# A change to a kernel

A Trainium2 kernel in Tile. Each change is traced through the code before it is run; then its result is given, and at the end why.

## The reference

~~~python
import math
import jax, jax.numpy as jnp
from jax import lax
import numpy as np
D_MODEL = 1024
BATCH = 1
SEQ = 4096
DEPTH = 1
D_MIX = D_MODEL
D_ATTN = D_MIX // 2
D_POOL = D_MIX - D_ATTN
HEAD_DIM = 64
N_Q_HEADS = D_ATTN // HEAD_DIM
N_KV_HEADS = 2
Q_PER_KV = N_Q_HEADS // N_KV_HEADS
D_KV = N_KV_HEADS * HEAD_DIM
WINDOW = 128
BLOCK = 128
N_BUCKETS = 32
MAX_DISTANCE = 128
POOL_WINDOWS = (2, 4, 8, 16)
N_POOL_GROUPS = len(POOL_WINDOWS)
POOL_GROUP = D_POOL // N_POOL_GROUPS
D_IN = 2 * D_ATTN + 2 * D_KV + 2 * D_POOL
EPS = 1e-6
NEG = -1e30
kernel_name = "hymba_bidir_swa_pool_hybrid"
def rmsnorm(x, g):
    xf = x.astype(jnp.float32)
    y = xf * lax.rsqrt(jnp.mean(xf * xf, axis=-1, keepdims=True) + EPS)
    return (y * g.astype(jnp.float32)).astype(x.dtype)
def t5_bucket(rel):
    nb = N_BUCKETS // 2
    max_exact = nb // 2
    ret = jnp.where(rel > 0, nb, 0)
    n = jnp.abs(rel)
    nf = jnp.maximum(n, 1).astype(jnp.float32)
    large = max_exact + (jnp.log(nf / max_exact) / math.log(MAX_DISTANCE / max_exact)
                         * (nb - max_exact)).astype(jnp.int32)
    large = jnp.minimum(large, nb - 1)
    return ret + jnp.where(n < max_exact, n, large)
def banded_attention(q, k, v, rel_bias, sink):
    B, S = q.shape[0], q.shape[1]
    nb = S // BLOCK
    qb = q.reshape(B, nb, BLOCK, N_KV_HEADS, Q_PER_KV, HEAD_DIM)
    pad = ((0, 0), (BLOCK, BLOCK), (0, 0), (0, 0))
    kp = jnp.pad(k, pad).reshape(B, nb + 2, BLOCK, N_KV_HEADS, HEAD_DIM)
    vp = jnp.pad(v, pad).reshape(B, nb + 2, BLOCK, N_KV_HEADS, HEAD_DIM)
    kw = jnp.concatenate([kp[:, :-2], kp[:, 1:-1], kp[:, 2:]], axis=2)
    vw = jnp.concatenate([vp[:, :-2], vp[:, 1:-1], vp[:, 2:]], axis=2)
    scale = HEAD_DIM ** -0.5
    s = jnp.einsum('bnqkgd,bnskd->bnkgqs', qb, kw).astype(jnp.float32) * scale
    qi = jnp.arange(BLOCK)[:, None]
    kj = jnp.arange(3 * BLOCK)[None, :]
    rel = (kj - BLOCK) - qi
    bias = rel_bias.astype(jnp.float32)[t5_bucket(rel)]
    bias = jnp.transpose(bias, (2, 0, 1)).reshape(N_KV_HEADS, Q_PER_KV, BLOCK, 3 * BLOCK)
    key_pos = jnp.arange(nb)[:, None] * BLOCK - BLOCK + jnp.arange(3 * BLOCK)[None, :]
    valid = (jnp.abs(rel) <= WINDOW)[None] & ((key_pos >= 0) & (key_pos < S))[:, None, :]
    s = jnp.where(valid[None, :, None, None], s + bias[None, None], NEG)
    sk = sink.astype(jnp.float32).reshape(1, 1, N_KV_HEADS, Q_PER_KV, 1, 1)
    m = jnp.maximum(jnp.max(s, axis=-1, keepdims=True), sk)
    p = jnp.exp(s - m)
    p = p / (jnp.sum(p, axis=-1, keepdims=True) + jnp.exp(sk - m))
    o = jnp.einsum('bnkgqs,bnskd->bnqkgd', p.astype(v.dtype), vw)
    return o.reshape(B, S, N_Q_HEADS * HEAD_DIM)
def multiscale_pool(u, pool_w, pool_scale):
    B, S, _ = u.shape
    uf = u.astype(jnp.float32)
    c = jnp.concatenate([jnp.zeros((B, 1, D_POOL), jnp.float32), jnp.cumsum(uf, axis=1)], axis=1)
    t = jnp.arange(S)
    outs = []
    for gi, w in enumerate(POOL_WINDOWS):
        left = w // 2
        right = w - 1 - left
        lo = jnp.maximum(t - left, 0)
        hi = jnp.minimum(t + right + 1, S)
        sl = slice(gi * POOL_GROUP, (gi + 1) * POOL_GROUP)
        cg = c[..., sl]
        mean = (cg[:, hi] - cg[:, lo]) / (hi - lo).astype(jnp.float32)[None, :, None]
        outs.append(mean - uf[..., sl])
    y = jnp.stack(outs, axis=2)
    y = jnp.einsum('bsgc,gcd->bsgd', y, pool_w.astype(jnp.float32)).reshape(B, S, D_POOL)
    return (y * pool_scale.astype(jnp.float32)).astype(u.dtype)
def setup_inputs(seed: int = 0) -> dict:
    key = jax.random.key(seed)
    ks = jax.random.split(key, 10)
    f32 = jnp.float32
    x = jax.random.normal(ks[0], (BATCH, SEQ, D_MODEL), f32)
    pre_norm_g = 1.0 + 0.05 * jax.random.normal(ks[1], (DEPTH, D_MODEL), f32)
    w_in = jax.random.normal(ks[2], (DEPTH, D_MODEL, D_IN), f32) * D_MODEL ** -0.5
    rel_bias = 0.5 * jax.random.normal(ks[3], (N_BUCKETS, N_Q_HEADS), f32)
    attn_sink = 0.5 * jax.random.normal(ks[4], (DEPTH, N_Q_HEADS), f32)
    pool_w = jax.random.normal(ks[5], (DEPTH, N_POOL_GROUPS, POOL_GROUP, POOL_GROUP), f32) * POOL_GROUP ** -0.5
    pool_scale = 1.0 + 0.1 * jax.random.normal(ks[6], (DEPTH, D_POOL), f32)
    w_out = jax.random.normal(ks[7], (DEPTH, D_MIX, D_MODEL), f32) * D_MIX ** -0.5
    post_norm_g = 1.0 + 0.05 * jax.random.normal(ks[8], (DEPTH, D_MODEL), f32)
    return {"x": x, "pre_norm_g": pre_norm_g, "w_in": w_in, "rel_bias": rel_bias,
            "attn_sink": attn_sink, "pool_w": pool_w, "pool_scale": pool_scale,
            "w_out": w_out, "post_norm_g": post_norm_g}
def reference(x, pre_norm_g, w_in, rel_bias, attn_sink, pool_w, pool_scale, w_out, post_norm_g):
    B, S, _ = x.shape
    splits = [D_ATTN, D_ATTN + D_KV, D_ATTN + 2 * D_KV,
              2 * D_ATTN + 2 * D_KV, 2 * D_ATTN + 2 * D_KV + D_POOL]
    for l in range(DEPTH):
        h = rmsnorm(x, pre_norm_g[l])
        proj = jnp.einsum('bsd,de->bse', h, w_in[l])
        q, k, v, g_a, u_p, g_p = jnp.split(proj, splits, axis=-1)
        q = q.reshape(B, S, N_Q_HEADS, HEAD_DIM)
        k = k.reshape(B, S, N_KV_HEADS, HEAD_DIM)
        v = v.reshape(B, S, N_KV_HEADS, HEAD_DIM)
        a = banded_attention(q, k, v, rel_bias, attn_sink[l]) * jax.nn.silu(g_a)
        p = multiscale_pool(u_p, pool_w[l], pool_scale[l]) * jax.nn.silu(g_p)
        mixed = jnp.einsum('bse,ed->bsd', jnp.concatenate([a, p], axis=-1), w_out[l])
        x = x + rmsnorm(mixed, post_norm_g[l])
    return x
_drawn_inputs = setup_inputs
def setup_inputs(seed=0):
    import zlib
    import numpy as np
    out = dict(_drawn_inputs(seed))
    spreads = {}
    factors = {'attn_sink': 8.0}
    for name, (base, spread) in spreads.items():
        noise = np.random.default_rng([zlib.crc32(name.encode()), seed]).standard_normal(out[name].shape)
        drawn = base * np.exp(spread * noise) if base else spread * noise
        out[name] = __import__('jax').numpy.asarray(drawn.astype(out[name].dtype))
    for name, factor in factors.items():
        out[name] = (out[name] * factor).astype(out[name].dtype)
    return out
~~~

## The kernel

This version passes the check below. Parts that the changes do not touch are left out, as marked.

~~~python
from contextlib import ExitStack
import numpy as np
import concourse.bass as bass
import concourse.tile as tile
from concourse import mybir
from concourse._compat import with_exitstack
F32 = mybir.dt.float32
F16 = mybir.dt.float16
BF16 = mybir.dt.bfloat16
I32 = mybir.dt.int32
AF = mybir.ActivationFunctionType
ALU = mybir.AluOpType
PSUM = bass.MemoryType.PSUM
DRAM = bass.MemoryType.DRAM
P = 128
S = 4096
D = 1024
# ... lines 18 to 20 left out
NB = S // P
# ... lines 22 to 30 left out
B_K, B_V, B_Q = 0, 1, 2
SB = 12
O11, O12, O21, O22, OT1, OT2, OT4, OT3 = range(8)
HK = KT // 2
UT = 2 * P
NU = S // UT
# ... lines 37 to 44 left out
class Steps:
# ... lines 46 to 67 left out
    def run(self):
        n_steps = len(self.steps)
        users = [[] for _ in range(n_steps)]
        open_deps = []
        for n, s in enumerate(self.steps):
# ... lines 73 to 84 left out
        while left:
            best = None
            for e, ns in waiting.items():
                if ns:
                    t = max(free[e], min(ready[n] for n in ns))
                    if best is None or t < best[0]:
# ... lines 91 to 96 left out
            _, us, _, _, _, _, dma = self.steps[n]
# ... lines 98 to 109 left out
        self.begun, self.end = begun, max(free.values())
        for n in sorted(range(n_steps), key=lambda n: (begun[n], n)):
            _, _, _, fn, args, _, _ = self.steps[n]
            fn(*args)
@with_exitstack
def hybrid_layer(ctx: ExitStack, tc, io, out):
    nc = tc.nc
    ctx.enter_context(nc.allow_low_precision("float16 pairs that carry a float32"))
    const = ctx.enter_context(tc.tile_pool(name="const", bufs=1))
    comm = ctx.enter_context(tc.tile_pool(name="comm", bufs=2))
    dram = ctx.enter_context(tc.tile_pool(name="dram", bufs=1, space=DRAM))
    gemm = ctx.enter_context(tc.tile_pool(name="gemm", bufs=1, space=PSUM))
# ... lines 122 to 136 left out
    gaf = const.tile([P, 1], F32, name="gaf")
# ... lines 138 to 152 left out
    x_scr = dram.tile([NU, P, 2, 2, HK, UT], F16, name="x_scr")
    yp_scr = dram.tile([NB, P, 4, P], F32, name="yp_scr")
    ga_scr = dram.tile([NB, P, 4, P], F32, name="ga_scr")
# ... lines 156 to 177 left out
    with ExitStack() as actx:
# ... lines 179 to 208 left out
        for q, places in ((GP, (4, 5, 6, 7, 6, 3, 20, 2)), (UU, (12, 13, 14, 15, 14, 11, 0, 10)),
                          (GA, (16, 17, 18, 19, 18, 8, 1, 9))):
            for op, i in enumerate(places):
# ... lines 212 to 243 left out
        def t_scalar(eng, out, in0, s1, op0, s2=None, op1=None):
            if op1 is None:
# ... lines 246 to 255 left out
        def square(m, i, src):
# ... lines 257 to 265 left out
        x_blk = [io["x"][b * P : (b + 1) * P, :] for b in range(NB)]
# ... lines 267 to 275 left out
        def tok(u):
            return slice(u * UT, u * UT + UT)
# ... lines 278 to 298 left out
        def gain_scale():
            m2 = comm.tile([P, 1], F32, name="m2", tag="m2")
            V.tensor_reduce(out=m2, in_=bc.pop("g"), axis=mybir.AxisListType.X, op=ALU.max)
# ... lines 302 to 314 left out
        def first_sum():
            bc["s"] = spread_tile(2, 1)
            for i in range(2):
                nc.tensor.matmul(
                    bc["s"][:, i : i + 1], xsq[:, 3, 0, i * P : (i + 1) * P], onesf[:, 0:1],
                    start=(i == 0), stop=True, skip_group_check=True,
                )
        def first_eps():
            t_scalar(V, ssq[0][:, 0:2], bc.pop("s"), EPS, ALU.add)
# ... lines 324 to 327 left out
        def spread(m, i):
            nc.tensor.matmul(
                bc[m][:, i * P : (i + 1) * P], rs4[:, i : i + 1].to_broadcast([P, P]), ident,
                start=True, stop=True, skip_group_check=True,
# ... lines 332 to 340 left out
        def norm(m, c, b, ts=slice(0, T)):
# ... lines 342 to 347 left out
        def b_out(m, c, v, u=None):
            x = xb[m % 2][:, :, :, v, c, :]
            return x.rearrange("p u b t -> p b u t") if u is None else x[:, u]
        def b_in(m, c, u=None):
            n = n_view(m, c)
            return n.rearrange("p b (u t) -> p b u t", u=2) if u is None else n[:, :, tok(u)]
# ... lines 354 to 378 left out
        do("POOL", 0.8, -3, first_root, slice(0, 2), r=["mhalf", "ssq0"], w=["rs0"])
        for i, t, k in ((2, xn1, "xn"), (3, NT[:, 2 * D : 3 * D], "ts")):
            ld(-2.5 + 0.1 * i, t, x_blk[i], 0.5, w=[k])
            do("ACT", 1.3, 14 + 0.1 * i, square, 0, i, t, w=[k, f"ssq0.{i}"])
        do("POOL", 1.0, -3, root, 0, slice(2, 4), r=["mhalf", "ssq0.2", "ssq0.3"], w=["rs1"])
# ... lines 384 to 417 left out
        def w_norm(z, group, i, n, b):
            if i == 0:
                n2_t[group] = psa.tile([P, n, P], F32, name=f"n2{group}", tag=f"n2{b}")
            for k in range(KT):
                nc.tensor.matmul(
                    n2_t[group][:, i], ones16, sqt[z][:, k * P : (k + 1) * P], start=(k == 0),
                    stop=(k == KT - 1), skip_group_check=True,
                )
        def w_scale(group, cols):
            scale_pow(sw[:, cols], n2_t.pop(group), 1e-20, W_SCALE)
# ... lines 428 to 431 left out
        def norms(keys, last, views, reads, group, cols):
            n, b = len(views), turn("n2")
            for i, (key, view, r) in enumerate(zip(keys, views, reads)):
# ... lines 435 to 438 left out
            do("DVE", 1.5, last, w_scale, group, cols, r=["gs"], w=[f"n2{b}", f"sw{group}"])
# ... lines 440 to 456 left out
        def plain_weights(q, scales, groups, keys):
            for i, op in enumerate((A11, A12, A21, A22)):
                pair(q, op, i, scales[i // 2], keys[i], groups[i // 2])
        def sum_weights(q, scale, group, key, step, eng, again=False):
# ... lines 461 to 466 left out
            if again:
                for n, op in enumerate((A11, A12, A22)):
# ... lines 469 to 479 left out
        norms([5, 5], 5, [tile_view(GP, i) for i in (0, 1)], [tile_keys(GP, i) for i in (0, 1)],
              "ga", slice(0, 2))
        norms([13, 13], 13, [tile_view(GP, i) for i in (2, 3)], [tile_keys(GP, i) for i in (2, 3)],
              "gb", slice(2, 4))
        def gp_gates():
            w_gates(cg0, slice(0, 4))
        def gp_flags():
# ... lines 487 to 491 left out
            w_gates(cg[:, 0:4], slice(0, 4))
# ... lines 493 to 495 left out
        plain_weights(GP, (sw[:, 0:1], sw[:, 2:3]), ("ga", "gb"), (9.5, 12.5, 16.0, 17.0))
        bank_t = {}
        y_n = [0]
        def bank(name, tag):
            if tag == "v":
                return psa.tile([P, 2, 2 * P], F32, name=name, tag="v")
            return gemm.tile([P, 2, 2 * P], F32, name=name, tag=f"acc{tag}")
        def mult(b, q, op, x, first, last, ks=range(HK)):
            for k in ks:
                for s in range(2):
                    for wv, xv in ((0, 0), (1, 0), (0, 1)):
                        nc.tensor.matmul(
                            b[:, s], wq[:, slot[q, op], wv, s, k, :], x[:, xv, k, :],
                            start=(first and k + s + wv + xv == 0),
                            stop=(last and k == HK - 1 and xv == 1),
                            skip_group_check=True,
                        )
        def product(bk, tag, q, op, x, first, last, ks=range(HK)):
            if first and ks[0] == 0:
                bank_t[bk] = bank(bk, tag)
            mult(bank_t[bk], q, op, x, first, last, ks)
# ... lines 517 to 524 left out
        def u_place(a, h):
            return ubuf[:, 2 * a : 2 * a + 2, 16 + h * UT : 16 + h * UT + UT]
        def s_place(a, h):
            return sg[:, 2 * a : 2 * a + 2, 8 + h * UT : 8 + h * UT + UT]
# ... lines 529 to 546 left out
        def plain(q, base):
            ops = {(0, 0): A11, (0, 1): A12, (1, 0): A21, (1, 1): A22}
            for n, (a, h) in enumerate(((0, 0), (1, 0), (0, 1), (1, 1))):
                tag = (2, "v", 0, 1)[tag_n[0] % 4]
                tag_n[0] += 1
                bk, bkey = f"plain{q}{a}{h}", f"bank{tag}"
                for kh in range(2):
                    for k in range(HK):
                        op = ops[a, kh]
                        do("PE", 0.66, base + SL * (2 * n + kh) + 0.66 * k, product, bk, tag, q, op,
# ... lines 557 to 559 left out
                if q == GP:
                    do("ACT", act(512) + 0.1, t,
                       lambda a=a, h=h, bk=bk: silu(
                           s_place(a, h), bank_t.pop(bk), a, GP, cg0),
                       r=["gates"], w=[bkey, f"sg{a}{h}"])
                elif q == UU:
                    do("ACT", act(512), t,
                       lambda a=a, h=h, bk=bk: u_scale(u_place(a, h), bank_t.pop(bk)),
                       r=extra[UU], w=[bkey, f"u{a}{h}"])
                else:
                    (i,) = ccs(1)
                    do("ACT", act(512) + 0.1, t,
                       lambda a=a, h=h, bk=bk, i=i: silu(cc[i], bank_t.pop(bk), a, GA),
# ... lines 573 to 577 left out
        def quad(m, q, g):
            base = M1 + SL * 7 * g
            y = g % 2
            Y, X, W = f"bank{y}", "bank2", "bankv"
# ... lines 582 to 585 left out
            def prod(slot, bk, tag, bkey, op, x, xk, first, last):
                for k in range(HK):
                    do("PE", SL / 4, base + SL * (slot + 0.25 * k), product, bk, tag, q, op, x,
                       first, last, range(k, k + 1),
# ... lines 590 to 597 left out
            def done(slot, bk, c, ck, bkey, a, h, final):
                def go():
                    z = bank_t.pop(bk) if final else bank_t[bk]
# ... lines 601 to 631 left out
            if q == UU:
                do("ACT", act(512), base + SL * 9 - EV,
                   lambda: A.activation(u_place(1, 0), bank_t.pop(yb), AF.Copy,
                                        scale=uf),
                   r=extra[q], w=[Y, "u10"])
            elif q == GP:
                do("ACT", act(512) + 0.1, base + SL * 9 - EV,
                   lambda: silu(s_place(1, 0), bank_t.pop(yb), 1, GP),
                   r=extra[q], w=[Y, "sg10"])
            else:
                c, ck = cc[ids[3]], f"cc{ids[3]}"
                do("ACT", act(512) + 0.1, base + SL * 9 - EV,
                   lambda: silu(c, bank_t.pop(yb), 1, GA), r=extra[q], w=[Y, ck])
# ... lines 645 to 700 left out
        norms(range(24, 28), 28, [tile_view(GA, i) for i in range(4)],
              [tile_keys(GA, i) for i in range(4)], "a4", slice(4, 8))
        def ga_flags():
            w_gates(cg[:, 4:8], slice(4, 8))
            t_scalar(V, gaf, sc[:, 4:5], GA_EVAC * H_SCALE, ALU.mult)
# ... lines 706 to 709 left out
        def u_prod(j, half):
            pp = n2_t["up", j, half] = psa.tile(
                [P, 4, P], F32, name=f"wup{j}_{half}", tag=f"wup{half}"
# ... lines 713 to 743 left out
        do("DVE", 1.5, U0 + 18, w_scale, "u4", slice(8, 12), r=["gs"], w=[f"n2{b}", "swu4", "u4"])
# ... lines 745 to 756 left out
        def prepare(m):
            key = start(m) - 55
            b = m % 2
            for i in range(4):
# ... lines 761 to 763 left out
                do("ACT", 1.3, t, square, m, i, xn, w=[k, f"ssq{m % 2}.{i}"])
            do("POOL", 1.0, key + 3, root, m, slice(0, 4), r=[f"ssq{m % 2}.{i}" for i in range(4)] + ["mhalf"],
# ... lines 766 to 786 left out
        def total_scale(name, cols):
            scale_of(sw[:, cols], n2_t.pop(name), 1e-20, W_SCALE)
            t_scalar(V, sc[:, cols], sw[:, cols], gh, ALU.mult)
            V.reciprocal(isc[:, cols], sc[:, cols])
        def wb_steps(j, key):
# ... lines 792 to 796 left out
            if j == B_V:
                norms([key], key + 2, [raw], [[rk]], f"b{j}", slice(si, si + 1))
            else:
                z, b = turn("sq"), turn("n2")
                do("ACT", act(D) + 0.2, key, total_square, z, raw, j, r=[rk], w=[f"sqt{z}", f"tot{j}"])
                do("PE", 0.1, key + 0.5, total_norm, j, slice(j, j + 1), b, r=["onesf", f"tot{j}"],
                   w=[f"n2{b}"])
                do("DVE", 1.3, key + 2, total_scale, j, slice(si, si + 1), r=["gs"],
# ... lines 805 to 858 left out
        def bias_scales():
            t_scalar(V, nsink, row_t["sk"], -1.0, ALU.mult)
            for h in range(NH):
                q = SB + B_Q + h % 4
                hs, qs, ks = slice(h, h + 1), slice(q, q + 1), slice(SB + B_K, SB + B_K + 1)
                tt(V, invc[:, hs], sc[:, qs], sc[:, ks], ALU.mult)
                tt(V, negc[:, hs], isc[:, qs], isc[:, ks], ALU.mult)
# ... lines 866 to 881 left out
        def out_sigma():
            m2 = comm.tile([P, 1], F32, name="m2", tag="m2")
            V.tensor_reduce(out=m2, in_=n2_t.pop("out"), axis=mybir.AxisListType.X, op=ALU.add)
# ... lines 885 to 888 left out
        def out_steps(key):
# ... lines 890 to 901 left out
            do("PE", 0.1, key + 33, total_norm, "out", slice(0, KT), b,
# ... lines 903 to 922 left out
        def wo_steps(k, key):
            w, v, t = RAW[:, 0], RAW[:, 1], RAW[:, 2]
            LO, HI = slice(0, 512), slice(512, D)
# ... lines 926 to 929 left out
            wo_keep(k, 0, O11, key + 2, 0)
# ... lines 931 to 934 left out
            wo_keep(k, 1, O21, key + 8, 1)
# ... lines 936 to 940 left out
            wo_keep(k, 0, OT4, key + 20, 3)
# ... lines 942 to 975 left out
    ps_s = ctx.enter_context(tc.tile_pool(name="ps_s", bufs=1, space=PSUM, reuse_waits="tile"))
    s_t = [ps_s.tile([P, 2, 512], F32, name=f"s{jj}") for jj in range(2)]
    ps_o = ctx.enter_context(tc.tile_pool(name="ps_o", bufs=1, space=PSUM, reuse_waits="tile"))
    wo = {
        o: pb1.tile([P, 2, HK, 512], F16, name=f"wo{o}")
        for o in (O11, O21, O22, OT1, OT2, OT4, OT3)
    }
    wo[O12] = wo[OT4]
    gpost = pb1.tile([P, D], F32, name="gpost")
    RK = 4 * UT
    k_all = pb1.tile([P, 2, RK], F16, name="k_all")
    q_t, v_t = {}, {}
# ... lines 988 to 992 left out
    def split(dst_h, dst_l, acc):
        nc.scalar.mul(dst_h, acc, QKV_EVAC)
        nc.vector.scalar_tensor_tensor(
            out=dst_l, in0=acc, scalar=QKV_EVAC, in1=dst_h, op0=ALU.mult, op1=ALU.subtract
        )
    def project_t(acc, j, x):
        n = 0
        for k in range(KT):
            kh, kt = divmod(k, HK)
            for w, v in ((wb_h, 0), (wb_l, 0), (wb_h, 1)):
                nc.tensor.matmul(
                    acc, w[:, j, k, :], x[:, kh, v, kt, :],
# ... lines 1005 to 1007 left out
    pt, p_t, nm_t, den_t, rd_t, pn_t = {}, {}, {}, {}, {}, {}
    def keys(b):
        return [kb for kb in range(3) if 0 <= b - 1 + kb < NB]
    plan = []
    def due(t, fn, *args):
        plan.append((t, len(plan), fn, args))
    def scores(b, half):
        u, tl = divmod(b, 2)
        tl *= P
        kbs = keys(b)
        nk = len(kbs) * P
        k0 = (b - 1 + kbs[0]) * P % RK
        cut = min(nk, RK - k0)
        segs = [(0, cut, k0)] + ([(cut, nk, 0)] if cut < nk else [])
        seen = [
            (32 * i * (kbs[0] == 0), nk - (96 - 32 * i) * (kbs[-1] == 2)) if b < NB - 2 else (0, nk)
            for i in range(4)
        ]
        for jj in range(2):
            s_ps = s_t[jj]
            for n, (qi, ki) in enumerate(((0, 0), (1, 0), (0, 1))):
                for s0, s1, kc in segs:
                    for hq, (lo, hi) in enumerate(seen):
                        c0, c1 = max(s0, lo), min(s1, hi)
                        for gg in range(2):
                            a = slice(64 * gg, 64 * gg + 64)
                            qs = slice(32 * hq, 32 * hq + 32)
                            nc.tensor.matmul(
                                s_ps[qs, gg, c0:c1],
# ... lines 1037 to 1039 left out
                                skip_group_check=True,
                            )
    def logits(b, half, i):
        kbs = keys(b)
        nk, lo, j0 = len(kbs) * P, kbs[0] * P, 2 * half
        if i == 0:
            nm_t[b, half] = pb.tile([P, 4], F32, name=f"nm{b}_{half}", tag="nm")
            den_t[b, half] = pb.tile([P, 4], F32, name=f"den{b}_{half}", tag="den")
            rd_t[b, half] = pb.tile([P, 4], F32, name=f"rd{b}_{half}", tag="rd")
            p = p_t[b, half] = pb.tile([P, 4, 3 * P + 1], F32, name=f"p{b}_{half}", tag="p")
            nc.gpsimd.tensor_copy(
                p.rearrange("p (g j) k -> p g j k", g=2)[:, :, :, nk],
                nsink.rearrange("p (g j) -> p g j", g=2)[:, :, j0 : j0 + 2],
            )
        jj, gg = divmod(i, 2)
        hh, h = 2 * gg + jj, 4 * gg + j0 + jj
        nc.vector.tensor_tensor_reduce(
            out=p_t[b, half][:, hh, :nk], in0=s_t[jj][:, gg, :nk],
            in1=bias[:, h, lo : lo + nk], scale=negc[:, h : h + 1], scalar=nsink[:, h : h + 1],
            op0=ALU.add, op1=ALU.min, accum_out=nm_t[b, half][:, hh : hh + 1],
        )
    def exps(b, half, i):
        nk = len(keys(b)) * P
        jj, gg = divmod(i, 2)
        hh = 2 * gg + jj
        p = p_t[b, half]
        nc.scalar.activation(
            p[:, hh, : nk + 1], p[:, hh, : nk + 1], AF.Exp, bias=nm_t[b, half][:, hh : hh + 1],
            scale=-1.0, accum_out=den_t[b, half][:, hh : hh + 1],
        )
    def denominators(b, half):
        den = den_t.pop((b, half))
        nc.vector.tensor_scalar(
            out=den, in0=den, scalar1=1.0 / P_SCALE, scalar2=None, op0=ALU.mult
        )
        nc.vector.reciprocal(rd_t[b, half], den)
    def prob_view(b, half):
        nk = len(keys(b)) * P
        return pn_t[b, half][:, : 8 * nk].rearrange("p (v h k) -> p v h k", v=2, h=4)
    def probs(b, half, i):
        nk = len(keys(b)) * P
        if i == 0:
            pn_t[b, half] = pb.tile(
                [P, 2 * 4 * 3 * P], F16, name=f"pn{b}_{half}", tag="pn", bufs=PN_BUFS
            )
        nc.scalar.activation(
            prob_view(b, half)[:, 0, i], p_t[b, half][:, i, :nk], AF.Copy,
            scale=rd_t[b, half][:, i : i + 1],
        )
    def rests(b, half, i):
        nk = len(keys(b)) * P
        pn4 = prob_view(b, half)
        nc.vector.scalar_tensor_tensor(
            out=pn4[:, 1, i], in0=p_t[b, half][:, i, :nk], scalar=rd_t[b, half][:, i : i + 1],
            in1=pn4[:, 0, i], op0=ALU.mult, op1=ALU.subtract,
        )
    def turn(b, half):
        kbs = keys(b)
        t = pb.tile([P, 2 * 4 * 3, P], F16, name=f"pt{b}_{half}", tag="pt", bufs=PT_BUFS)
        t4 = t[:, : 8 * len(kbs), :]
        nc.sync.dma_start(t4, pn_t[b, half][:, : 8 * len(kbs) * P], transpose=True)
        pt[b, half] = t4.rearrange("p (v g j k) q -> p v g j k q", v=2, g=2, j=2)
    def softmax(b, half, t):
        for i in range(4):
            due(t + 0.1 + 0.67 * i, logits, b, half, i)
            due(t + 0.8 + 0.8 * i, exps, b, half, i)
            due(t + 4.5 + 0.6 * i, probs, b, half, i)
            due(t + 5.1 + 0.62 * i, rests, b, half, i)
        due(t + 4.3, denominators, b, half)
        due(t + 7.8, turn, b, half)
    kv_t = {}
    def proj_k(u, i):
        kv_t[u] = gemm.tile([P, 2, UT], F32, name=f"kv{u}", tag=f"acc{i}")
        project_t(kv_t[u][:, 0], B_K, x_half(u))
    def proj_v(u):
        x = x_half(u)
        av = kv_t[u][:, 1].rearrange("p (b d) -> p b d", b=2)
        for i in range(2):
            n = 0
            for k in range(KT):
                kh, kt = divmod(k, HK)
                for v, w in ((0, wb_h), (0, wb_l), (1, wb_h)):
                    nc.tensor.matmul(
                        av[:, i], x[:, kh, v, kt, i * P : (i + 1) * P], w[:, B_V, k, :],
                        start=(n == 0), stop=(n == 3 * KT - 1),
                    )
                    n += 1
    def keep_k(u):
        ts = slice(u * UT % RK, u * UT % RK + UT)
        split(k_all[:, 0, ts], k_all[:, 1, ts], kv_t[u][:, 0])
    def keep_v(u):
# ... lines 1131 to 1138 stand in the diff
        q_t[u, half] = pb.tile([P, 2, 2, UT], F16, name=f"q{u}_{half}", tag=f"q{half}", bufs=1)
        split(q_t[u, half][:, 0], q_t[u, half][:, 1], kv_t.pop((u, half)))
    ga_t, o_t = {}, {}
# ... lines 1142 to 1169 stand in the diff
        return spare[tile][:, start : start + n]
    def spare32(tile, i):
        return spare16(tile, 2 * D * i, 2 * D).bitcast(F32)
    def high(u, name, f):
        if u:
            tag = {"12": "s1", "22": "s3"}.get(name, name)
            y = pb.tile([P, 4, 2, P], F16, name=f"y{name}_{u}", tag=f"y{tag}", bufs=1)
        else:
            n = 1024 * ("22", "12", "11", "21").index(name)
            y = spare16("l", 2048 + n, 1024).rearrange("p (k v t) -> p k v t", k=4, v=2)
        y_t[u, name] = y
        nc.scalar.copy(y[:, :, 0], f(u))
    def low(u, name, f, eng=nc.gpsimd):
        y = y_t[u, name]
        eng.tensor_tensor(out=y[:, :, 1], in0=f(u), in1=y[:, :, 0], op=ALU.subtract)
    def pair(t, u, name, f):
        due(t, high, u, name, f)
        due(t + 0.65, low, u, name, f)
    def a11(u):
        return at[2 * u + 1]
    def a21(u):
        return at[2 * u]
    def a12(u):
        return yf[u, 1]
    def a22(u):
        return yf[u, 0]
    def a_s1(u):
        return yf[u, 2]
    def pool_in(u, i):
        yf[u, i] = pb.tile([P, 4, P], F32, name=f"yf{i}_{u}", tag=f"yf{i}", bufs=1)
        nc.sync.dma_start(yf[u, i], yp_scr[2 * u + i])
    def sum1(u):
        yf[u, 2] = pb.tile([P, 4, P], F32, name=f"s1_{u}", tag="s1", bufs=1)
        nc.vector.tensor_tensor(out=yf[u, 2], in0=a21(u), in1=a22(u), op=ALU.add)
    def sum3(u):
        nc.vector.tensor_tensor(out=a21(u), in0=a21(u), in1=a11(u), op=ALU.subtract)
    def sum2(u):
        nc.vector.tensor_tensor(out=a11(u), in0=a_s1(u), in1=a11(u), op=ALU.subtract)
    def sum4(u):
        nc.gpsimd.tensor_tensor(out=a12(u), in0=a12(u), in1=a11(u), op=ALU.subtract)
    def sums(u, t):
        due(t, sum1, u)
        due(t + 0.05, sum3, u)
        due(t + 0.1, sum2, u)
        pair(t + 1.4, u, "s2", a11)
        pair(t + 10.0, u, "s3", a21)
        pair(t + 10.6, u, "s1", a_s1)
        due(t + 5.0, sum4, u)
        pair(t + 11.3, u, "s4", a12)
    LO, HI = slice(0, 512), slice(512, D)
    last_z = {}
    def last_product(i, name, o, c, first):
        if first:
            n = {(1, 0): 0, (1, 1): 2, (0, 0): 1}.get((i, c))
            last_z[i, c] = (
                gemm.tile([P, 512], F32, name=f"z{i}{c}", tag=f"acc{n}") if n is not None
                else s_t[0][:, 0]
            )
        y = y_t[0, name]
        n = 0
        for k in range(HK):
            for yi, wi in ((0, 0), (0, 1), (1, 0)):
                nc.tensor.matmul(
                    last_z[i, c], y[:, k, yi, :], wo[o][:, wi, k, :],
                    start=(first and n == 0), stop=(not first and n == 3 * HK - 1),
                    skip_group_check=True,
                )
                n += 1
    def last_gain(i, c):
        cs = (LO, HI)[c]
        nc.vector.tensor_tensor(
            out=mo_t[0][i][:, cs], in0=last_z[i, c], in1=gpost[:, cs], op=ALU.mult
        )
    def last_square(i, c):
        junk = pb.tile([P, 512], BF16, name=f"jkz{i}{c}", tag="junk", bufs=1)
        nc.scalar.activation(
            junk, last_z[i, c], AF.Square, scale=2.0**-5,
            accum_out=ss_t[0][:, 2 * i + c : 2 * i + c + 1],
        )
    def product(u, name, o, tag, acc=None):
        y = y_t.pop((u, name))
        if acc is None:
            z_t[u, tag] = gemm.tile([P, 512], F32, name=f"m{name}_{u}", tag=f"acc{tag}")
        n = 0
        for k in range(HK):
            for yi, wi in ((0, 0), (0, 1), (1, 0)):
                nc.tensor.matmul(
                    z_t[u, tag], y[:, k, yi, :], wo[o][:, wi, k, :],
                    start=(n == 0 and acc is None), stop=(n == 3 * HK - 1),
                    skip_group_check=True,
                )
                n += 1
    def open_unit(u):
        if u > 1:
            mo_t[u] = [
                pb.tile([P, D], F32, name=f"mo{u}_{i}", tag=f"mo{i}", bufs=1) for i in range(2)
            ]
        else:
            mo_t[u] = [spare32("x", 2 * u + i) for i in range(2)]
        ss_t[u] = pb.tile([P, 4], F32, name=f"ss{u}", tag="ss")
    def begin(u):
        open_unit(u)
        nc.scalar.copy(mo_t[u][0][:, HI], z_t[u, 0])
    def square(u, i, c, bank=None):
        junk = pb.tile([P, 512], BF16, name=f"jkb{u}_{i}{c}", tag="junk", bufs=1)
        src = mo_t[u][i][:, (LO, HI)[c]] if bank is None else z_t[u, bank]
        nc.scalar.activation(
            junk, src, AF.Square, scale=2.0**-5, accum_out=ss_t[u][:, 2 * i + c : 2 * i + c + 1]
        )
    def gain11(u):
        nc.vector.tensor_tensor(
            out=mo_t[u][0][:, LO], in0=z_t[u, 0], in1=gpost[:, LO], op=ALU.mult
        )
    def gain(u, i, cs, eng=nc.gpsimd):
        mo = mo_t[u][i][:, cs]
        eng.tensor_tensor(out=mo, in0=mo, in1=gpost[:, cs], op=ALU.mult)
    def add(u, dst, src, bank):
        (i, c), (k, e) = dst, src
        mo = mo_t[u]
        nc.vector.tensor_tensor(out=mo[i][:, c], in0=z_t[u, bank], in1=mo[k][:, e], op=ALU.add)
    def load_xr(u, i):
        b = 2 * u + 1 - i
        if u > 1:
            xr_t[b] = pb.tile([P, D], F32, name=f"xr{b}", tag=f"xr{i}", bufs=1)
        else:
            xr_t[b] = spare32("h", b - 1) if b else spare32("l", 0)
        nc.sync.dma_start(xr_t[b], io["x"][b * P : (b + 1) * P, :])
    def mean(u, i):
        ss = ss_t[u]
        ms = pb.tile([P, 1], F32, name=f"ms{u}_{i}", tag="ms")
        nc.vector.tensor_scalar(
            out=ms, in0=ss[:, 2 * i : 2 * i + 1], scalar1=ss[:, 2 * i + 1 : 2 * i + 2],
            scalar2=epss, op0=ALU.add, op1=ALU.add,
        )
        rs_t[u, i] = pb.tile([P, 1], F32, name=f"rs{u}_{i}", tag="rs")
        nc.gpsimd.tensor_tensor(out=rs_t[u, i], in0=ms, in1=mhalf, op=ALU.pow)
    def residual(u, i, cs):
        xr = xr_t[2 * u + 1 - i][:, cs]
        nc.vector.scalar_tensor_tensor(
            out=xr, in0=mo_t[u][i][:, cs], scalar=rs_t[u, i], in1=xr, op0=ALU.mult, op1=ALU.add
        )
    def store(u, i, cs):
        b = 2 * u + 1 - i
        nc.sync.dma_start(out[b * P : (b + 1) * P, cs], xr_t[b][:, cs])
    def load_wo(o):
        nc.sync.dma_start(wo[o], w_scr[o])
    def load_gain():
        nc.sync.dma_start(
            gpost, io["g_post"].rearrange("(o a) -> o a", o=1).to_broadcast([P, D])
        )
    now = [0.0]
    dummy = pb1.tile([P, 1], F32, name="dummy")
    def pe(us, fn, *args):
        due(now[0], fn, *args)
        now[0] += us
        return now[0]
    free = [0.0, 0.0]
    def visit(b, half):
        now[0] = max(now[0], free[0])
        t = max(pe(1.1, scores, b, half), free[1])
        softmax(b, half, t)
        free[:] = t + 2.9, t + 7.9
    def do_kv(u, i=2, late=0.0):
        pe(2.6, proj_k, u, i)
# ... lines 1334 to 1343 stand in the diff
        else:
# ... lines 1345 to 1351 stand in the diff
        t = pe(M, product, u, "12", O21, 0, True)
        due(t, square, u, 0, 0, 0)
        due(t + 0.1, gain11, u)
    def mix_p6(u):
        due(pe(M, product, u, "s2", OT2, 1), add, u, (0, HI), (0, HI), 1)
    def mix_p7(u):
        t = pe(M, product, u, "s3", OT3, 0)
        due(t - 2.0, add, u, (1, HI), (0, HI), 0)
        due(t - 1.9, add, u, (1, LO), (1, HI), 2)
        due(t + 1.4, square, u, 1, 0)
        due(t + 2.0, gain, u, 1, LO)
    def mix_p5(u):
        t = pe(M, product, u, "s1", OT1, 1)
        due(t, add, u, (1, HI), (1, HI), 1)
        due(t + 0.7, square, u, 1, 1)
        due(t + 1.4, gain, u, 1, HI)
        finish(u, 1, t + 4.0)
    def mix_p3(u):
        t = pe(M, product, u, "s4", O22, 1, True)
        due(t, add, u, (0, HI), (0, HI), 1)
        due(t + 0.7, square, u, 0, 1)
        due(t + 1.4, gain, u, 0, HI)
        finish(u, 0, t + 4.0)
    def finish(u, i, t):
        due(t, mean, u, i)
        due(t + 2.0, residual, u, i, slice(0, D))
        due(t + 3.4, store, u, i, slice(0, D))
    u = NU - 1
    for o in (OT4, O11, O21, OT2):
        due(0.0, load_wo, o)
    due(0.1, load_gain)
    due(0.1, pool_in, u, 0)
    due(0.1, pool_in, u, 1)
    do_kv(u)
    due(now[0] + 1.0, lambda: nc.scalar.activation(dummy, mhalf, AF.Exp))
    do_q(u, 0)
    now[0] += 1.0
    for b in reversed(range(2, NB)):
        u = b // 2
        t0 = now[0]
        due(t0 + 10.0, load_ga, b)
        if b % 2 == 0 and 0 < b < NB - 2:
            due(t0 + 9.0, load_xr, u + 1, 1)
# ... lines 1395 to 1401 stand in the diff
            do_kv(u - 1, 2, 2.5)
            now[0] += 3.0
        elif b == NB - 3:
# ... lines 1405 to 1411 stand in the diff
            do_kv(u - 1, 1)
            mix_p2(u + 1)
            mix_p6(u + 1)
# ... lines 1415 to 1435 stand in the diff
        if b % 2 and b < NB - 1:
            due(now[0] - 1.0, pool_in, u, 0)
            due(now[0] + 2.0, pool_in, u, 1)
        if b % 2 and 1 < b < NB - 3:
            pair(t0 + 8.1, u + 1, "22", a22)
            pair(t0 + 8.7, u + 1, "12", a12)
        elif b == NB - 2:
            pair(t0 + 13.6, u, "22", a22)
            pair(t0 + 14.0, u, "12", a12)
    z = now[0]
    V, G = nc.vector, nc.gpsimd
    def at_(t, fn, *args):
        due(z + t, fn, *args)
    def soft(b, half, tl, te, td, tp, tr, tt):
        for i in range(4):
            at_(tl + 0.62 * i, logits, b, half, i)
            at_(te + 0.65 * i, exps, b, half, i)
            at_(tp + 0.55 * i, probs, b, half, i)
            at_(tr + 0.62 * i, rests, b, half, i)
        at_(td, denominators, b, half)
        at_(tt, turn, b, half)
    def cast(th, tw, u, name, f, eng):
        at_(th, high, u, name, f)
        at_(tw, low, u, name, f, eng)
    def ending(u, i, tm, tr, split=False):
        at_(tm, mean, u, i)
        for n, cs in enumerate((LO, HI) if split else (slice(0, D),)):
            at_(tr + 0.7 * n, residual, u, i, cs)
            at_(tr + 1.3 + 0.7 * n, store, u, i, cs)
    at_(0.0, scores, 1, 0)
    at_(1.1, product, 2, "s3", OT3, 0)
# ... lines 1467 to 1488 stand in the diff
    at_(53.7, last_product, 1, "21", O12, 1, False)
    soft(1, 0, 2.4, 3.1, 7.1, 7.5, 7.6, 10.3)
    soft(1, 1, 16.5, 17.2, 20.6, 21.0, 21.1, 23.6)
    soft(0, 0, 24.9, 25.6, 29.4, 29.5, 29.7, 31.7)
    soft(0, 1, 31.6, 32.3, 36.5, 36.7, 36.8, 38.8)
    at_(4.8, add, 2, (1, HI), (0, HI), 0)
    at_(5.5, add, 2, (1, LO), (1, HI), 2)
    at_(6.2, add, 2, (1, HI), (1, HI), 1)
    at_(7.0, square, 2, 1, 0)
    at_(9.9, square, 2, 1, 1)
    at_(11.5, add, 2, (0, HI), (0, HI), 1)
    at_(12.3, square, 2, 0, 1)
    at_(11.1, gain, 2, 1, LO, V)
    at_(11.8, gain, 2, 1, HI, V)
    ending(2, 1, 10.9, 12.5)
    at_(38.7, gain, 2, 0, HI, V)
    ending(2, 0, 13.8, 39.4)
    cast(5.8, 6.4, 1, "22", a22, G)
    cast(6.4, 10.2, 1, "12", a12, G)
    at_(9.0, begin, 1)
    at_(13.7, gate, 2)
    at_(14.4, sum1, 1)
    at_(15.1, sum3, 1)
    at_(15.8, sum2, 1)
# ... lines 1513 to 1520 stand in the diff
    at_(27.0, add, 1, (1, HI), (0, HI), 0)
    at_(27.7, add, 1, (1, LO), (1, HI), 2)
    at_(28.5, square, 1, 1, 0)
    at_(28.6, add, 1, (1, HI), (1, HI), 1)
    at_(31.2, square, 1, 1, 1)
    at_(36.5, add, 1, (0, HI), (0, HI), 1)
    at_(37.7, square, 1, 0, 1)
    at_(40.7, gain, 1, 1, LO, V)
    at_(41.4, gain, 1, 1, HI, V)
    ending(1, 1, 40.0, 42.1)
    at_(43.4, gain, 1, 0, HI, V)
    ending(1, 0, 40.1, 44.1)
    cast(24.7, 26.1, 0, "22", a22, G)
    cast(34.6, 35.0, 0, "12", a12, G)
    at_(33.9, gate, 1)
    cast(34.5, 35.6, 0, "11", a11, V)
    at_(45.9, gate, 0)
    cast(46.7, 47.3, 0, "21", a21, V)
    at_(30.0, open_unit, 0)
    for i, t in ((0, 48.5), (1, 53.7)):
        for c in range(2):
            at_(t + 2.6 * c - 0.09, last_square, i, c)
            at_(t + 2.6 * c - 0.05, last_gain, i, c)
        ending(0, i, t + 2.53, t + 5.0, True)
    at_(0.5, load_xr, 1, 1)
    at_(0.6, load_xr, 1, 0)
    at_(5.0, load_ga, 1)
    at_(10.4, load_xr, 0, 1)
    at_(10.5, load_xr, 0, 0)
    at_(16.0, load_ga, 0)
    at_(16.6, pool_in, 0, 0)
    at_(17.4, load_wo, O12)
    at_(27.0, pool_in, 0, 1)
    E = mybir.EngineType
    with tc.manual_schedule(engines={E.PE, E.DVE, E.Activation, E.Pool, E.SP}):
        for t, n, fn, args in sorted(plan, key=lambda s: s[:2]):
            fn(*args)
def math_sqrt(v):
    return float(v) ** 0.5
def _bucket_table():
    rel = np.arange(512) - 255
    n = np.abs(rel)
    nf = np.maximum(n, 1).astype(np.float32)
    large = 8 + (
        np.log(nf / np.float32(8)).astype(np.float32) / np.float32(np.log(16.0)) * np.float32(8)
    ).astype(np.int32)
    b = np.where(rel > 0, 16, 0) + np.where(n < 8, n, np.minimum(large, 15))
    return (np.arange(32)[:, None] == b[None, :]).astype(np.float32)
def _edge_table():
    t = np.concatenate([np.arange(8), np.arange(S - 8, S)])
    rows = []
    for w in (2, 4, 8, 16):
        left, right = w // 2, w - 1 - w // 2
        rows.append(w / (np.minimum(t + right + 1, S) - np.maximum(t - left, 0)))
    return np.asarray(rows, np.float32)
def kernel(x, pre_norm_g, w_in, rel_bias, attn_sink, pool_w, pool_scale, w_out, post_norm_g):
    import concourse.bacc as bacc
    from concourse.bass_utils import run_bass_kernel_spmd
    x2 = np.asarray(x).reshape(S, D)
    w = np.asarray(w_in).reshape(D, 2304)
    wo = np.asarray(w_out).reshape(D, D)
    def tiles(cols, n):
        return np.ascontiguousarray(cols.reshape(KT, P, n, P).transpose(2, 1, 0, 3))
    ga = w[:, 768:1280].reshape(D, 2, 4, 64).transpose(0, 2, 1, 3).reshape(D, 512)
    wq = w[:, :512].reshape(D, 2, 4, 64).transpose(0, 2, 1, 3).reshape(D, 512)
    wo_a = wo[:512].reshape(2, 4, 64, D).transpose(1, 0, 2, 3).reshape(512, D)
    key = np.arange(3 * P)[None, :] - P - np.arange(P)[:, None]
    arrays = {
        "x": np.ascontiguousarray(x2),
        "xT": np.ascontiguousarray(x2.T),
        "g_pre": np.ascontiguousarray(np.asarray(pre_norm_g).reshape(KT, P).T),
        "ident": np.eye(P, dtype=np.float32),
        "w_a": np.concatenate([tiles(w[:, 1792:2304], 4), tiles(ga, 4)], axis=0),
        "w_uT": np.ascontiguousarray(w[:, 1280:1792].T.reshape(4, P, D)),
        "w_b": tiles(np.concatenate([w[:, 512:640], w[:, 640:768], wq], axis=1), 6),
        "rel_bias": np.ascontiguousarray(np.asarray(rel_bias)),
        "sink": np.ascontiguousarray(np.asarray(attn_sink).reshape(NH)),
        "pool_w": np.ascontiguousarray(np.asarray(pool_w).reshape(4, P, P)),
        "pool_scale": np.ascontiguousarray(np.asarray(pool_scale).reshape(4, P).T),
        "w_out": np.concatenate([wo_a, wo[512:]], axis=0).reshape(KT, P, D),
# ... lines 1601 to 1617 left out
~~~

## The check

Each version is built for the chip and then run in the instruction-level simulator with its race detector on. The run must end, and the outputs must be finite and agree with the reference within bounds. A version can fail by a data race, a semaphore race, a deadlock, NaN or inf, wrong values, a read of memory that it has not written, or a refusal by the build. The simulator fills memory that was never written with NaN and refuses most reads of bytes that still belong to an earlier tile. Tile gives a tile its slot at its first write; tiles of one tag take their slots in the order in which the code first writes them, while other ready work may be reordered; a deadlock over slots is found when the kernel is built.

## Change 1, to the kernel above

~~~diff
--- before.py
+++ after.py
@@ -1131,8 +1131,8 @@
         v = pb.tile([P, 2, 2, P], F16, name=f"vv{u}", tag="v", bufs=3)
         split(v[:, 0], v[:, 1], kv_t.pop(u)[:, 1].rearrange("p (b d) -> p b d", b=2))
         v_t[u] = v
-    def proj_q(u, half):
-        kv_t[u, half] = gemm.tile([P, 2, UT], F32, name=f"aq{u}_{half}", tag=f"acc{half}")
+    def proj_q(u, half, bank):
+        kv_t[u, half] = gemm.tile([P, 2, UT], F32, name=f"aq{u}_{half}", tag=f"acc{bank}")
         for jj in range(2):
             project_t(kv_t[u, half][:, jj], B_Q + 2 * half + jj, x_half(u))
     def keep_q(u, half):
@@ -1142,28 +1142,48 @@
     def load_ga(b):
         ga_t[b] = pb.tile([P, 4, P], F32, name=f"gb{b}", tag="gb")
         nc.sync.dma_start(ga_t[b], ga_scr[b])
-    def values(b):
+    def values(b, bank):
         kbs = keys(b)
-        o_ps = o_t[b] = ps_o.tile([P, 4, P], F32, name=f"o{b}", tag="o")
-        last = 3 * len(kbs) - 1
+        if bank is None:
+            other = s_t[1][:, 0]
+        else:
+            other = gemm.tile([P, 512], F32, name=f"p{b}", tag=f"acc{bank}")
+        o_t[b] = [
+            t[:, : 2 * P].rearrange("p (h j q) -> p h j q", h=2, j=2)
+            for t in (ps_o.tile([P, 512], F32, name=f"o{b}", tag="o"), other)
+        ]
+        terms = ((0, 0), (1, 0), (0, 1))
+        LOW, TOP = slice(0, P // 2), slice(P // 2, P)
+        def part(half, kb, ks, side, vi, pi, start=False, stop=False):
+            ku, kt = divmod(b - 1 + kb, 2)
+            for g in range(2):
+                a = slice(64 * g, 64 * g + 64)
+                nc.tensor.matmul(
+                    o_t[b][side][a, half], v_t[ku][ks, vi, kt, a],
+                    pt[b, half][ks, pi, g, :, kb - kbs[0], (LOW, TOP)[side]],
+                    start=start, stop=stop, skip_group_check=True,
+                )
         for half in range(2):
-            n = 0
-            for i, kb in enumerate(kbs):
-                ku, kt = divmod(b - 1 + kb, 2)
-                v = v_t[ku]
-                for vi, pi in ((0, 0), (1, 0), (0, 1)):
-                    for g in range(2):
-                        a = slice(64 * g, 64 * g + 64)
-                        nc.tensor.matmul(
-                            o_ps[a, 2 * half : 2 * half + 2], v[:, vi, kt, a],
-                            pt[b, half][:, pi, g, :, i, :], start=(n == 0), stop=(n == last),
-                        )
-                    n += 1
+            for kb, sides in ((1, (0, 1)), (0, (0,)), (2, (1,))):
+                if kb in kbs:
+                    for n, (vi, pi) in enumerate(terms):
+                        for side in sides:
+                            part(half, kb, slice(0, P), side, vi, pi, start=(kb == 1 and n == 0))
+        for half in range(2):
+            for n, (vi, pi) in enumerate(terms):
+                if 2 in kbs:
+                    part(half, 2, slice(0, P), 0, vi, pi, stop=(n == 2))
+                if 0 in kbs:
+                    part(half, 0, slice(0, P), 1, vi, pi, stop=(n == 2))
     def gate(b):
         at[b] = pb.tile([P, 4, P], F32, name=f"at{b}", tag="at")
-        nc.vector.scalar_tensor_tensor(
-            out=at[b], in0=o_t.pop(b), scalar=gaf, in1=ga_t.pop(b), op0=ALU.mult, op1=ALU.mult
-        )
+        o, ga = o_t.pop(b), ga_t.pop(b)
+        for side in range(2):
+            qs = slice(64 * side, 64 * side + 64)
+            nc.vector.scalar_tensor_tensor(
+                out=at[b][:, :, qs], in0=o[side].rearrange("p h j q -> p (h j) q"), scalar=gaf,
+                in1=ga[:, :, qs], op0=ALU.mult, op1=ALU.mult,
+            )
     at, yf, y_t, mo_t, z_t, ss_t, xr_t, rs_t = {}, {}, {}, {}, {}, {}, {}, {}
     spare = {"x": XB1, "h": XB0, "l": XT0}
     def spare16(tile, start, n):
@@ -1334,10 +1354,10 @@
         t = pe(2.8, proj_v, u)
         due(t + late, keep_k, u)
         due(t + late + 0.5, keep_v, u)
-    def do_q(u, half, late=0.0):
-        due(pe(5.3, proj_q, u, half) - half + late, keep_q, u, half)
-    def attend(b):
-        t = pe(2.1, values, b)
+    def do_q(u, half, late=0.0, bank=1):
+        due(pe(5.3, proj_q, u, half, bank) - half + late, keep_q, u, half)
+    def attend(b, bank):
+        t = pe(2.0, values, b, bank)
         due(t, gate, b)
         if b % 2:
             pair(t + 0.8, b // 2, "11", a11)
@@ -1345,7 +1365,7 @@
             sums(b // 2, t + 0.7)
     M = 2.6
     def mix_p1(u):
-        due(pe(M, product, u, "11", O11, 0) - 2.0, begin, u)
+        due(pe(M, product, u, "11", O11, 0) - 0.2, begin, u)
     def mix_p4(u):
         pe(M, product, u, "22", OT4, 2)
     def mix_p2(u):
@@ -1395,7 +1415,7 @@
             due(t0 + 9.0, load_xr, u + 1, 0)
         visit(b, 0)
         if b == NB - 1:
-            do_q(u, 1, 2.8)
+            do_q(u, 1, 2.8, 0)
             due(now[0] + 0.1, load_x, u - 2)
             now[0] += 2.5
             visit(b, 1)
@@ -1405,7 +1425,7 @@
             due(free[1], load_wo, OT3)
             mix_p4(u + 1)
             mix_p1(u + 1)
-            attend(b + 1)
+            attend(b + 1, 1)
             visit(b, 1)
             due(free[1], load_wo, OT1)
             due(free[1] + 8.0, load_wo, O22)
@@ -1415,21 +1435,21 @@
         elif b % 2:
             mix_p3(u + 2)
             do_kv(u - 1)
-            attend(b + 1)
+            attend(b + 1, 0)
             visit(b, 1)
+            mix_p4(u + 1)
             mix_p1(u + 1)
-            mix_p4(u + 1)
+            mix_p6(u + 1)
             mix_p2(u + 1)
-            mix_p6(u + 1)
         else:
             do_q(u - 1, 0, 2.0 * (b == NB - 2))
             if b < NB - 2:
-                attend(b + 1)
+                attend(b + 1, 0)
             visit(b, 1)
-            do_q(u - 1, 1, 2.0 * (b == NB - 2))
+            do_q(u - 1, 1, 2.0 * (b == NB - 2), int(b < NB - 2))
             due(now[0] + 2.1, load_x, u - 3)
             if b == NB - 2:
-                attend(b + 1)
+                attend(b + 1, 1)
             elif b > 2:
                 mix_p7(u + 1)
                 mix_p5(u + 1)
@@ -1467,22 +1487,22 @@
     at_(3.7, product, 2, "s1", OT1, 1)
     at_(6.3, product, 1, "11", O11, 0)
     at_(8.9, product, 2, "s4", O22, 1, True)
-    at_(11.5, values, 2)
+    at_(11.5, values, 2, 2)
     at_(13.6, scores, 1, 1)
-    at_(14.7, product, 1, "22", OT4, 2)
-    at_(17.3, product, 1, "12", O21, 0, True)
+    at_(14.7, product, 1, "12", O21, 0, True)
+    at_(17.3, product, 1, "22", OT4, 2)
     at_(19.9, scores, 0, 0)
     at_(20.8, product, 1, "s2", OT2, 1)
     at_(23.4, product, 1, "s3", OT3, 0)
     at_(26.0, product, 1, "s1", OT1, 1)
     at_(28.6, scores, 0, 1)
     at_(29.5, last_product, 1, "22", O21, 0, True)
-    at_(32.1, values, 1)
+    at_(32.1, values, 1, 2)
     at_(34.2, product, 1, "s4", O22, 1, True)
     at_(36.8, last_product, 1, "22", O22, 1, True)
     at_(39.4, last_product, 0, "12", O21, 0, True)
     at_(42.0, last_product, 0, "12", O22, 1, True)
-    at_(44.6, values, 0)
+    at_(44.6, values, 0, None)
     at_(45.9, last_product, 0, "11", O11, 0, False)
     at_(48.5, last_product, 0, "11", O12, 1, False)
     at_(51.1, last_product, 1, "21", O11, 0, False)
@@ -1513,8 +1533,8 @@
     at_(16.55, sum4, 1)
     cast(16.6, 18.9, 1, "s2", a11, V)
     cast(18.0, 18.1, 1, "s3", a21, G)
-    at_(19.9, gain11, 1)
-    at_(20.4, square, 1, 0, 0, 0)
+    at_(17.4, gain11, 1)
+    at_(17.8, square, 1, 0, 0, 0)
     cast(23.5, 24.2, 1, "s1", a_s1, V)
     at_(23.45, add, 1, (0, HI), (0, HI), 1)
     cast(24.8, 25.0, 1, "s4", a12, G)
~~~

### Trace

1. The hunks in diff order.
 - `proj_q` takes `bank`; tag `acc{bank}` replaces `acc{half}`.
 - `values(b, bank)`: the single `[P,4,P]` tile becomes two banks, one per 64-query side: pool tag `o` plus either an `acc` tile or `s_t[1][:, 0]`. A new nested `part` has new start and stop flags, and the loops run in two phases.
 - `gate` becomes two DVE instructions, one per side, writing `at[b][:, :, qs]`.
 - `do_q` and `attend` take a bank; the time of `values` goes from 2.1 to 2.0.
 - `begin` in `mix_p1` moves from -2.0 to -0.2.
 - The main loop passes banks and reorders to p4, p1, p6, p2.
 - The ending gives `values` banks 2, 2, None, swaps "12" and "22", and moves `gain11` and `square` earlier.

2. `proj_q` and the `acc` tags. In steady state for even b, `do_q(u-1, 0)` uses acc1. Its previous holder is p6's "s2" tile, whose `add` is due at p6's end, with p2 (2.6) in between. `do_q(u-1, 1)` takes acc1 again; `keep_q` of half 0 is due at the end of its projection, before `values` (2.0) and `scores` (1.1). p5 then takes acc1 after p7, while `keep_q` of half 1 is due 1.0 before that projection ends. For b = NB-2, half 1 takes acc0 and `attend(b+1, 1)` takes acc1, with `keep_q` of half 0 due 2.0 late but 6.4 of PE time in between. Every reader is issued before the next writer of its slot, so no cycle shows.

3. `values` operand shapes. `o_t[b][side]` is a view of 256 of 512 columns: h·128 + j·64 + q. `o_t[b][side][a, half]` is [64, 2, 64]. The stationary operand `v_t[ku][ks, vi, kt, a]` is [128, 64], since every call passes `slice(0, P)`. The moving operand `pt[b, half][ks, pi, g, :, kb - kbs[0], ...]` is [128, 2, 64]. Contraction is 128, 64 output partitions, 128 columns, all in one bank. These are legal. PSUM keeps its size: three `acc` banks, four for `s_t`, one for `o`.

4. Does each query side still receive every key block? Phase one gives side 0 blocks 1 and 0, and side 1 blocks 1 and 2. Phase two gives side 0 block 2 and side 1 block 0. At b = 5, all three blocks reach both sides in all three terms. Coverage is complete, as long as the terms accumulate.

5. Accumulation by hand for b = 5, side 0, g = 0 (partitions 0-63, quadrants 0 and 1).
 - half 0, kb 1, n 0: `start=(kb == 1 and n == 0)` is true. The bank's bits are cleared in quadrants 0 and 1; columns 0-127 are overwritten and their bits set.
 - half 0, remaining kb 1 terms and all kb 0 terms: start false, so columns 0-127 accumulate.
 - half 1, kb 1, n 0: start is true again, in the same bank and the same two quadrants, at columns 128-255.

 What does this second start do to columns 0-127? The Trainium skill's PSUM page states that a first-matmul flag clears the written bits over the whole 2 KiB bank in the quadrants written, whichever columns it writes, and leaves the data. The bits of columns 0-127 are now clear while half 0 still has terms outstanding.

6. The outstanding terms are in the second `for half in range(2):` loop. For half 0, `part(half, 2, slice(0, P), 0, vi, pi, stop=(n == 2))` has start false. At n = 0 the bits of columns 0-127 are clear, so the matmul overwrites the sum of blocks 1 and 0. Terms n = 1 and 2 then add to that replacement. The final content of side 0, half 0 is block 2's product alone. Side 1, half 0 likewise ends with block 0's product alone. Half 1 is intact, as no start follows its own. g = 1 behaves the same in quadrants 2 and 3.

7. Could anything rescue step 6? The Trainium skill's TensorE page says matmuls start and complete in program order, so the second start always precedes phase two. Separate banks per side do not help, because both halves share each bank. `skip_group_check=True` is passed, and the `stop` flag has no effect on the bits per the PSUM page. The old loop finished all of half 0 before the start of half 1, so its clearing was harmless. The printed `mult` sets start only when `k + s + wv + xv == 0`, so its s = 1 columns rely on this same bank-wide clear.

8. Edges. b = NB-1 has `kbs` [0, 1]: side 0 has no phase-two term, so its half 0 survives, but side 1 is overwritten by block 0. b = 0 has `kbs` [1, 2]: side 0 is overwritten by block 2 and side 1 survives. Interior blocks lose both sides.

9. Size of the error. Half 0 holds two of the four heads of each KV group, so four of eight heads. For them block 1, which holds the query's own position, is dropped, while the denominators still count it. The result is finite. It passes through `gate` into `at`, the output products and the post norm, whose statistic is also altered. This is far above float16-pair rounding.

10. `gate`. The two DVE instructions read all 256 written columns of each bank, with `(h j)` merging at step 64 into [P, 4, 64]. One PSUM input and one SBUF tensor input are legal. They write disjoint `qs` columns of `at[b]`, and together they cover it, so no unwritten bytes are read.

11. `begin` and the reorder. `begin` copies `z_t[u, 0]` at p1's end minus 0.2. p2, which accumulates into the same tile, comes after p6, 2.6 later, so `begin` is issued first. The "22" buffer is consumed by p4 at about 1.1 after the `attend` end, before "s3" reuses its tag at 10.7. "12" is consumed by p2 at about 8.9, before "s1" at 11.3. "s2" is cast at 2.1 and 2.75, ahead of p6 at about 6.3.

12. The ending. `values` 2 takes acc2 at 11.5 after `add` at 5.5; `gate` at 13.7 precedes "22" at 17.3. `values` 1 takes acc2 at 32.1 after `add` at 27.7; `gate` at 33.9 precedes `last_product` (1,1) at 36.8. `values` 0 uses `s_t[1][:, 0]` at 44.6, after the last `logits` near 33.5. "12" at 14.7 follows `begin` at 9.0, and `gain11` at 17.4 follows "12". "22" is issued at 17.3, before "s3" takes its buffer at 18.0.

13. Weighing: slots, order and shapes show no earlier failure. The second start in each bank is certain on every schedule and leaves finite but wrong attention for half the heads. The forecast is wrong values.

Verdict before the run: it gives wrong values (chance of passing: 4 in 100).

### Result

The version gave wrong values.

~~~text
output 0 (1, 4096, 1024): relative error 6.278e-02 (under 2e-2 is asked for); farthest at (0, 3802, 31): -1.425513744354248 for -2.145124912261963
~~~

## Trying a fix

Steps 5 and 6 found it: the second start in each bank makes half 0's phase-two terms overwrite its sum. The message's relative error 6.278e-02 fits that, and row 3802 lies in block 29, at query 90, so in side 1 of an interior block.

~~~diff
--- before.py
+++ after.py
@@ -1169,5 +1169,8 @@
                     for n, (vi, pi) in enumerate(terms):
                         for side in sides:
-                            part(half, kb, slice(0, P), side, vi, pi, start=(kb == 1 and n == 0))
+                            part(
+                                half, kb, slice(0, P), side, vi, pi,
+                                start=(half == 0 and kb == 1 and n == 0),
+                            )
         for half in range(2):
             for n, (vi, pi) in enumerate(terms):
~~~

Each side's bank now gets one start per `g`, at half 0, which clears the bits of every column in the quadrants it writes. Half 1's first term then finds clear bits at columns 128-255 and overwrites, and phase two adds to both halves. No instruction, tile or operand changes. The risk left is a second value fault or ordering fault that the first one hid; the printed slots and readers show none. Chance of passing: 93 in 100.

The patched version passed the check.

The pass confirms that the second start in each bank was the fault; the patched version was not run on a chip. The patch cures it by leaving one start per side and `g`, on half 0's first term. It adds no order and gives up neither the split over two banks nor the two phases. The change's slot, bank and time hunks passed only together, so none is proven alone.

## Why change 1 failed

The deciding rule is the zero region on the Trainium skill's PSUM page: the whole 2 KiB bank by the quadrants written. A chip would likewise return wrong sums without an error (not run). In the kernel before the change the same two starts were harmless, because half 0 was finished before half 1 started.

The trace in hindsight. Steps 5 and 6 decided it, by following the second start through the shared bank to the overwriting phase-two term; step 7 rightly excluded a rescue by matmul order or by the stop flag. Recounted: 6.4 is 1.1 + 5.3 (step 2); 10.7 and 11.3 are 0.7 + 10.0 and 0.7 + 10.6 (step 11); the last logits fall at 31.6 + 3 × 0.62 = 33.46 (step 12). The failing run bears out step 9's finite error and step 13's forecast of wrong values. The patched version's pass supports steps 2, 11 and 12 in the simulator, since the patch leaves the slots, banks and planned times untouched.

To carry over. When accumulation groups that share a PSUM bank and quadrants are reordered so that one is left open while another begins, check every start flag: a later start makes the open group's next matmul overwrite its partial sum.
